# A change to a kernel

A Trainium2 kernel in raw Bass. Each change is traced through the code before it is run; then its result is given, and at the end why.

## The inputs

From the reference program:

~~~python
D_MODEL = 1024
BATCH = 1
SEQ = 1024
DEPTH = 1
D_MIX = D_MODEL
D_SGU = D_MIX // 2
SGU_GROUPS = 4
SGU_GROUP_DIM = D_SGU // SGU_GROUPS
CHUNK = 128
N_HEADS = 8
HEAD_DIM = (D_MIX - D_SGU) // N_HEADS
N_KV_HEADS = 2
GQA_GROUP = N_HEADS // N_KV_HEADS
ROT_DIM = HEAD_DIM // 4
ROPE_THETA = 500000.0
IDX_HEADS = 8
IDX_DIM = 64
TOPK_MAX = 256
Q_BLOCK = 128
D_FF = 4 * D_MODEL
EPS = 1e-6
COL_SIZES = (D_SGU, D_SGU,
             N_HEADS * HEAD_DIM,
             N_KV_HEADS * HEAD_DIM,
             N_KV_HEADS * HEAD_DIM,
             IDX_HEADS * IDX_DIM,
             IDX_DIM,
             IDX_HEADS)
D_IN = sum(COL_SIZES)
_first_inputs = first_inputs
_narrow_inputs = first_inputs
RWKV_WIDTH = D_MODEL // 2
RWKV_HEAD = 64
RWKV_HEADS = RWKV_WIDTH // RWKV_HEAD
DECAY_LORA = 64
AAA_LORA = 64
GATE_LORA = 128
LNX_EPS = 64e-5
DECAY_SCALE = math.exp(-0.5)
SSM_WIDTH = D_MODEL // 2
SSM_GROUP = 16
SSM_GROUPS = SSM_WIDTH // SSM_GROUP
SSM_STATE = 64
def setup_inputs(seed=0):
    out = dict(first_inputs(seed))
    for name, value in second_inputs(seed + 1).items():
        if name != "x":
            out[name + "_2"] = value
    return out
def setup_inputs(seed=0):
    import zlib
    import numpy as np
    out = dict(_drawn_inputs(seed))
    spreads = {}
    factors = {}
    for name, (base, spread) in spreads.items():
        noise = np.random.default_rng([zlib.crc32(name.encode()), seed]).standard_normal(out[name].shape)
        drawn = base * np.exp(spread * noise) if base else spread * noise
        out[name] = __import__('jax').numpy.asarray(drawn.astype(out[name].dtype))
    for name, factor in factors.items():
        out[name] = (out[name] * factor).astype(out[name].dtype)
    return out
~~~

## The kernel

This version passes the check below. Parts that the changes do not touch are left out, as marked.

~~~python
from contextlib import ExitStack
import numpy as np
import concourse.bass as bass
from concourse import mybir
P = 128
S = 1024
D = 1024
HALF = 512
KT = D // P
NT = S // P
D_SGU = 512
HEADS = 8
# ... lines 13 to 25 left out
DECAY_SCALE = float(np.exp(-0.5))
# ... lines 27 to 61 left out
        self.sem = nc.alloc_semaphore(name) if ctx is None else ctx.enter_context(nc.semaphore(name))
# ... lines 63 to 66 left out
    def __init__(self, of, base, every=1):
        self.sem, self.of, self.base, self.every = of.sem, of, base, every
    def at(self, count):
        return self.of.n + self.base + self.every * count
class Core:
# ... lines 72 to 75 left out
        self.psum = ctx.enter_context(nc.psum_tensor("psum", [P, 8, HALF], F32))
# ... lines 77 to 104 left out
    def sbuf(self, ctx, name, shape, dt=F32):
# ... lines 106 to 108 left out
        turn, self.ring_turn = self.ring_turn, self.ring_turn + 1
# ... lines 110 to 120 left out
    def flag(self, name):
        if self.passing is None:
            return Signal(self.nc, self.ctx, name)
        self.passing.append(Signal(self.nc, None, name))
        return self.passing[-1]
# ... lines 126 to 132 left out
    def col(self, name, t=0, n=1):
        at = COL_AT[name][0] + t
        return self.cols[:, at:at + n]
    def const(self, name):
        at, n = CONST_AT[name]
# ... lines 138 to 140 left out
        self.eng, self.of, self.n = eng, of, of.n
# ... lines 142 to 145 left out
    def wait(self, n=None):
# ... lines 147 to 151 left out
    sem, value = chain
# ... lines 153 to 169 left out
def rms_norm(nc, K, ctx, src, tiles, out, gain, bias=None, add=None, size=None, eps="eps",
             side=None, store=None):
    size = size or tiles * P
    with ExitStack() as ctx:
        sq = K.sbuf(ctx, "squares", [P, 2, S])
        odd = K.sbuf(ctx, "odd_squares", [P, S])
        root = K.sbuf(ctx, "root", [P, S])
        pairs = tiles // 2
# ... lines 178 to 277 left out
def opening(nc, K, x, of, cos, sin, room, w_val):
    LATER = 2 * KT
    FIRST_BY_PE, ALTERNATE = KT + 1, 3
    psum = K.psum
    with ExitStack() as ctx:
# ... lines 283 to 285 left out
        part, row, sq = room[:, 0, :], room[0:1, 1, :], room[:, 2:4, :]
# ... lines 287 to 294 left out
        _, after = K.turn_of_ring()
        by_pe = [s for s in range(FIRST_BY_PE, LATER) if (s - FIRST_BY_PE) % 2 == 0 or s > FIRST_BY_PE + 2 * (ALTERNATE - 1)]
        by_dve = [s for s in range(LATER) if s not in by_pe]
        at = {}
# ... lines 299 to 305 left out
        with nc.Block() as block:
# ... lines 307 to 363 left out
            def _(dve):
# ... lines 365 to 377 left out
                def scale(t):
                    dve.wait_ge(K.root_ready.sem, root0 + 2)
                    c.step(dve.tensor_tensor(out=x[:, t, :], in0=x[:, t, :], in1=root, op=ALU.mult))
# ... lines 381 to 442 left out
def rotated_product(nc, K, x, parts, rot, cos, sin, room, val, w_idx, w_val):
# ... lines 444 to 446 left out
    psum = K.psum
    used0, loaded0 = K.slab_used.n + RING, [f.n for f in K.slab_loaded]
    ahead, after = K.turn_of_ring()
    assert ahead
    with ExitStack() as ctx:
# ... lines 452 to 464 left out
        def wait_used(eng, t):
            eng.wait_ge(K.slab_used.sem, used0 + t + 1)
        with nc.Block() as block:
# ... lines 468 to 522 left out
            def _(act):
                for k in range(KT):
                    round_tile(act, K, k, x, high)
                for t in range(N):
# ... lines 527 to 529 left out
                    act.activation(rot[:, t, :], two(2 * (t % 2)), ACT.Copy).then_inc(K.acc_free.sem, 1)
# ... lines 531 to 591 left out
SCORED = [7, 6, 5, 4, 3, 2]
SIGNED = 2
HALF_ULP = 2.0 ** -24 * (1 + 2.0 ** -20)
def index_scores(nc, K, rot, w_idx, score, bits):
    QI, KI, BANKS, RELUS = 5, 9, 4, 3
    steps = [(b, h) for b in SCORED for h in range(HEADS)]
    with ExitStack() as ctx:
        relu = K.sbuf(ctx, "relu_scores", [P, RELUS, S])
        scores_ready, relu_done, score_added, causal_done = (
            K.flag(n).sem for n in ("scores_ready", "relu_done", "score_added", "causal_done"))
        psum = K.psum
        def keys(bank, n):
            if n <= HALF:
                return psum[:, bank, 0:n]
            return psum[:, bank:bank + 2, :].rearrange("p b f -> p (b f)")[:, 0:n]
        with nc.Block() as block:
# ... lines 608 to 642 left out
            def _(pool):
# ... lines 644 to 652 left out
                for a, b in enumerate(SCORED):
                    pool.wait_ge(score_added, HEADS * (a + 1))
# ... lines 655 to 658 left out
def select_and_gate(nc, K, parts, merged, score, bits, rot, found):
# ... lines 660 to 668 left out
    ahead, after = K.turn_of_ring()
    assert ahead
    with ExitStack() as ctx:
# ... lines 672 to 693 left out
        gated_squared = K.sq_ready
# ... lines 695 to 698 left out
        (slab_rounded, slab_split, token_ready, token_gelued, gate_gelued, squared, mean_made, power_set, inverted, normed, mask_made,
         mix_ready, mix_biased, test_made, signs_counted, narrow_folded) = (K.flag(n).sem for n in (
# ... lines 701 to 705 left out
        with nc.Block() as block:
# ... lines 707 to 716 left out
            def _(pe):
# ... lines 718 to 792 left out
                for t, squares in enumerate(gated_squares):
                    pe.wait_ge(gated_squared.sem, gated_squared.n + t + 1)
# ... lines 795 to 798 left out
            def _(act):
# ... lines 800 to 818 left out
                def round_slab(slot):
                    act.wait_ge(K.slab_loaded[slot].sem, loaded0[slot] + 16)
                    act.activation(w_high[:, slot, :], K.ring[:, slot, :], ACT.Copy).then_inc(slab_rounded, 1)
                def round_half(t):
                    act.wait_ge(K.slab_used.sem, used0 + RING + 2)
                    act.wait_ge(K.slab_loaded[t].sem, loaded0[t] + 32)
                    act.activation(half_of(t, w_high), K.ring[:, t, 0:HALF], ACT.Copy).then_inc(slab_rounded, 1)
                def count_signs(i):
                    act.wait_ge(test_made, i + 1)
                    for j in range(SIGNED):
# ... lines 829 to 831 left out
                        act.activation(signs[:, j, 0:(b + 1) * P], score[:, score_at(b):score_at(b + 1)], ACT.Sign,
                                       scale=side[:, j:j + 1], bias=test[:, j:j + 1].bitcast(F32),
# ... lines 834 to 850 left out
                for t, squares in enumerate(gated_squares):
                    act.wait_ge(K.pool_done.sem, pool0 + 2 * t + 2)
                    act.activation(squares, zu[:, t, :], ACT.Square).then_inc(gated_squared.sem, 1)
            @block.gpsimd
            def _(pool):
# ... lines 856 to 877 left out
                def invert(n):
                    pool.wait_ge(squared, n + 1)
                    pool.tensor_scalar(ms[:, n, :], ms[:, n, :], 1.0 / P, EPS, op0=ALU.mult, op1=ALU.add).then_inc(mean_made, 1)
                    pool.wait_ge(mean_made, n + 1)
                    pool.wait_ge(power_set, 1)
                    pool.tensor_tensor(out=ms[:, n, :], in0=ms[:, n, :], in1=power[:].broadcast_to([P, 4]), op=ALU.pow) \
                        .then_inc(inverted, 1)
                def scale(n):
                    pool.wait_ge(inverted, n + 1)
                    z = zv[:, n, :].rearrange("p (g f) -> p g f", g=4)
                    pool.tensor_tensor(out=z, in0=z, in1=ms[:, n, :].unsqueeze(2).broadcast_to([P, 4, P]), op=ALU.mult) \
                        .then_inc(normed, 1)
                def gated(m):
# ... lines 891 to 894 left out
                pool.memset(power[:], -0.5).then_inc(power_set, 1)
# ... lines 896 to 898 left out
                GATED = {26: (0, 1), 29: (2, 3)}
# ... lines 900 to 920 left out
            def _(dve):
                c = Chain(dve, K.dve_done)
                def add_bias(m):
# ... lines 924 to 927 left out
                    dve.scalar_tensor_tensor(
                        out=mixed[m].rearrange("p (n t) -> p n t", n=4),
                        in0=K.psum[:, m, :].rearrange("p (n t) -> p n t", n=4), scalar=K.col("g_sgu_v", g),
# ... lines 931 to 933 left out
                def keys(j):
                    b = SCORED[j]
                    return score[:, score_at(b):score_at(b + 1)]
                def count_above(j, limit, op=ALU.is_ge):
                    if counted[j % 2]:
                        c.wait(counted[j % 2])
                    counted[j % 2] = c.step(dve.tensor_scalar(
                        above[:, j % 2, 0:(SCORED[j] + 1) * P], keys(j), limit, None, op0=op, op1=ALU.add,
# ... lines 942 to 947 left out
                def count_folded(i):
                    dve.wait_ge(narrow_folded, FOLDS * (folded.index(i) + 1))
# ... lines 950 to 963 left out
                def add_mod_bias():
                    dve.wait_ge(K.pe_done.sem, pe0 + 1)
                    c(dve.tensor_tensor(out=K.mod[:, 16:48], in0=K.psum[:, 7, 0:32], in1=K.col("b_ada", 16, 32),
                                        op=ALU.add))
                    dve.scalar_tensor_tensor(out=K.mod[:, 32:40], in0=K.mod[:, 32:40], scalar=1.0,
                                             in1=K.col("g_pre_ffn", 0, 8), op0=ALU.add, op1=ALU.mult)
                    for first, gain in ((16, "g_post_mix"), (40, "g_post_ffn")):
                        ins = dve.tensor_tensor(out=K.mod[:, first:first + 8], in0=K.mod[:, first:first + 8],
                                                in1=K.col(gain, 0, 8), op=ALU.mult)
# ... lines 973 to 996 left out
                for i in range(31):
# ... lines 998 to 1001 left out
                    for m in BIASED.get(i, ()):
# ... lines 1003 to 1032 left out
    K.pe_done.n += 1
    K.sq_ready.n += len(GATED_SQUARES)
    mod_made.n += 1
    K.slab_used.n += slabs
    for f in K.slab_loaded:
        f.n += 32
def attend(nc, K, rot, val, never, found, out, gated):
    Q, KK = 0, 4
# ... lines 1041 to 1052 stand in the diff
        equal, rank = K.sbuf(ctx, "equal", [P, S]), K.sbuf(ctx, "rank", [P, S])
        count, need = K.sbuf(ctx, "count", [P, 1]), K.sbuf(ctx, "ties_needed", [P, 1])
        turned = K.sbuf(ctx, "p_turned_sbuf", [P, 2, NT, 2, 4, P])
        low = K.sbuf(ctx, "minus_max", [P, 2, HEADS])
        total = K.sbuf(ctx, "exp_sum", [P, SUMS, HEADS])
        y_t = K.sbuf(ctx, "y_by_feature", [P, 2, HALF])
        y = K.sbuf(ctx, "y_by_token", [P, 2, HEADS, HD])
        scrap = K.sbuf(ctx, "square_out", [P, HEADS * HD])
# ... lines 1061 to 1073 stand in the diff
        def keys(bank, n):
            if n <= HALF:
# ... lines 1076 to 1092 stand in the diff
            if i >= 2 * HEADS:
                eng.wait_ge(pv_ready, i // HEADS - 1)
        with nc.Block() as block:
            @block.gpsimd
            def _(pool):
                for h in range(2):
                    half = gated[:, 3, h * HALF:(h + 1) * HALF]
# ... lines 1100 to 1105 stand in the diff
                    pool.wait_ge(mean_made, a + 1)
                    pool.tensor_tensor(out=m, in0=m, in1=power[:], op=ALU.pow).then_inc(inverted, 1)
            @block.tensor
            def _(pe):
                def logits(p):
                    pair = (2 * p, 2 * p + 1)
                    b = steps[2 * p][0]
                    n = (b + 1) * P
# ... lines 1114 to 1124 stand in the diff
                                mm.then_inc(logits_ready, 1)
                def turn(i):
                    b = steps[i][0]
                    pe.wait_ge(exp_done, i + 1)
                    for half in range(1 if b < 4 else 2):
                        n = bank_of[(i, half)]
                        if n >= 2:
                            wait_copied(pe, n - 2)
                        for k in range(4 * half, min(b + 1, 4 * half + 4)):
                            mm = pe.transpose(psum[:, TURNED + n % 2, (k % 4) * P:(k % 4 + 1) * P],
                                              logit[:, i % COPIES, k * P:(k + 1) * P], K.const("ident"))
                        mm.then_inc(p_turned, 1)
                def values(a, part):
                    b = order[a]
                    if part == 0:
                        n = last_bank[HEADS * (a + 1) - 1]
                        wait_copied(pe, n - 1)
                        wait_copied(pe, n)
                        if a >= 2:
                            pe.wait_ge(y_stored, a - 1)
                    for k in range(part * (b + 1) // 4, (part + 1) * (b + 1) // 4):
                        for g in range(2):
                            mm = pe.matmul(psum[g * HD:(g + 1) * HD, VALUES + a % 2, :], val[:, k, g * HD:(g + 1) * HD],
                                           turned[:, a % 2, k, g].rearrange("p j t -> p (j t)"),
                                           start=(k == 0), stop=(k == b), skip_group_check=True)
                    if part == 3:
                        mm.then_inc(pv_ready, 1)
                def by_token(a):
                    pe.wait_ge(y_evicted, a + 1)
                    for j in range(4):
                        mm = pe.transpose(psum[:, VALUES + a % 2, j * P:(j + 1) * P], y_t[:, a % 2, j * P:(j + 1) * P],
                                          K.const("ident"))
                    mm.then_inc(y_by_token, 1)
                def turn_y(a):
                    pe.wait_ge(y_scaled, a + 1)
                    flat = y[:, a % 2].rearrange("p h d -> p (h d)")
                    for j in range(4):
                        mm = pe.transpose(psum[:, VALUES + a % 2, j * P:(j + 1) * P], flat[:, j * P:(j + 1) * P],
                                          K.const("ident"))
                    mm.then_inc(y_turned, 1)
                def sum_gated():
                    pe.wait_ge(gated_squared.sem, gated_squared.n + 1)
                    for h in range(2):
                        mm = pe.matmul(psum[:, GATED_SUM + h, :], K.const("ones"), gated_squares[:, h * HALF:(h + 1) * HALF],
                                       start=False, stop=True)
                    mm.then_inc(gated_summed.sem, 1)
                for p in range(pairs + 5):
                    if p < pairs:
# ... lines 1173 to 1198 stand in the diff
                    b, u = steps[i]
                    a, n = i // HEADS, (b + 1) * P
                    act.wait_ge(logits_masked, i + 1)
                    if u == 0 and a >= SUMS:
                        act.wait_ge(y_made, a - SUMS + 1)
                    act.activation(logit[:, i % COPIES, 0:n], logit[:, i % COPIES, 0:n], ACT.Exp, scale=-1.0,
                                   bias=low[:, a % 2, u:u + 1], accum_out=total[:, a % SUMS, u:u + 1]) \
                        .then_inc(exp_done, 1)
                def evict(a):
                    act.wait_ge(pv_ready, a + 1)
                    act.activation(y_t[:, a % 2, :], psum[:, VALUES + a % 2, :], ACT.Copy).then_inc(y_evicted, 1)
                def mean_square(a):
                    act.wait_ge(y_made, a + 1)
                    if a:
                        act.wait_ge(y_squared, a)
                    act.activation(scrap[:], y[:, a % 2].rearrange("p h d -> p (h d)"), ACT.Square,
                                   accum_out=ms[:, a % 2:a % 2 + 1]).then_inc(y_squared, 1)
                def root_gated():
                    act.wait_ge(gated_summed.sem, gated_summed.n + 1)
                    act.activation(gated_root, psum[:, GATED_SUM:GATED_SUM + 2, :].rearrange("p b f -> p (b f)"), ACT.Ln,
                                   scale=1.0 / D_SGU, bias=K.col("eps")).then_inc(gated_rooted.sem, 1)
                    act.wait_ge(gated_rooted.sem, gated_rooted.n + 1)
                    act.activation(gated_root, gated_root, ACT.Exp, scale=-0.5).then_inc(gated_rooted.sem, 1)
                for i in range(len(steps) + 8):
                    if i < len(steps):
                        exponentials(i)
                    if i == 3:
                        act.wait_ge(K.pool_done.sem, K.pool_done.n + 2)
# ... lines 1227 to 1244 stand in the diff
                selected = []
                c(dve.memset(away[:], AWAY))
                def select(j, part):
                    s, n = never[:, score_at(SCORED[j]):score_at(SCORED[j] + 1)], (SCORED[j] + 1) * P
                    found_j, same, at = found[:, j:j + 1].bitcast(F32), equal[:, 0:n], rank[:, 0:n]
                    if part == 0:
                        c(dve.tensor_scalar(above[:, 0:n], s, found_j, None, op0=ALU.is_gt, op1=ALU.add,
# ... lines 1252 to 1260 left out
                    if part == 4:
                        c(dve.scalar_tensor_tensor(out=s, in0=s, scalar=found_j, in1=same, op0=ALU.is_le, op1=ALU.mult))
                        selected.append(c.n)
                def mask(i):
                    b, u = steps[i]
                    a, n = i // HEADS, (b + 1) * P
                    if u == 0 and b in SCORED:
                        c.wait(selected[a - 1])
# ... lines 1269 to 1275 stand in the diff
                def divide(a):
                    dve.wait_ge(exp_done, HEADS * (a + 1))
                    dve.reciprocal(total[:, a % SUMS, :], total[:, a % SUMS, :]).then_inc(sum_inverted, 1)
                    dve.wait_ge(y_by_token, a + 1)
                    dve.wait_ge(sum_inverted, a + 1)
                    if a >= 2:
                        dve.wait_ge(y_turned, a - 1)
                    dve.tensor_tensor(out=y[:, a % 2], in0=psum[:, VALUES + a % 2, :].rearrange("p (h d) -> p h d", d=HD),
                                      in1=total[:, a % SUMS, :].unsqueeze(2).broadcast_to([P, HEADS, HD]), op=ALU.mult) \
                        .then_inc(y_made, 1)
                def mean(a):
                    m = ms[:, a % 2:a % 2 + 1]
                    dve.wait_ge(y_squared, a + 1)
                    dve.tensor_scalar(m, m, 1.0 / (HEADS * HD), EPS, op0=ALU.mult, op1=ALU.add).then_inc(mean_made, 1)
                def scale(a):
                    m = ms[:, a % 2:a % 2 + 1]
                    dve.wait_ge(inverted, a + 1)
                    flat = y[:, a % 2].rearrange("p h d -> p (h d)")
                    dve.tensor_scalar(flat, flat, m, None, op0=ALU.mult).then_inc(y_scaled, 1)
                def store(a):
                    b = order[a]
                    dve.wait_ge(y_turned, a + 1)
                    dve.tensor_tensor(out=out[:, :, b * P:(b + 1) * P],
# ... lines 1299 to 1335 stand in the diff
def mix_and_ffn(nc, K, x_twin, room_twin, hid_twin, weights, x_from, w_up, w_down, gain, bias, first, x_dram, kept, out=None):
    OUTS, MIX, PAIRS, STEPS = 4, 2 * KT, FT // 2, 56
    SLOTS, REC = 6, 7 * HALF
    x_kept, p1_kept_dram, hid_dram, s2_dram = kept
    ahead, after = K.turn_of_ring()
    assert ahead
    halves = (slice(0, HALF), slice(HALF, S))
    (x, x_operand), (room, room_operand), (hid_b, hid_operand) = x_twin, room_twin, hid_twin
    psum = K.psum
# ... lines 1345 to 1357 left out
    for who, many in SQUARES:
        begin.append(len(takers))
        for _ in range(many):
            counts[who] += 1
            takers.append((who, counts[who]))
# ... lines 1363 to 1368 left out
    order.append(("p3", PAIRS - 1))
    ended = {p: n + 1 for n, p in enumerate(order)}
    steps = [("p1", u) for u in range(8)] + [("p2", u) for u in range(8)] + [("p65", k) for k in range(PAIRS)]
    steps += [("p7", u) for u in range(8)] + [("p4", 0)] + [("p3", u) for u in range(8)] + [("p4", u) for u in range(1, 8)]
    assert len(steps) == STEPS
# ... lines 1374 to 1376 left out
    for n, (what, _) in enumerate(steps):
        w_landed.append((w_landed[n - 3] if n >= 3 else 0) + 16 * W_LOADS[what])
        tiles_by.append((tiles_by[-1] if n else 0) + (2 if what == "p65" else 1) * OUTS)
        w_adds_by.append((w_adds_by[-1] if n else 0) + {"p65": 2, "p7": 1, "p3": 1}.get(what, 0))
    made = [0]
    with ExitStack() as ctx:
        pairs, pairs_operand = K.twin(ctx, "h_half", [P, 2 * KT * HALF])
# ... lines 1384 to 1412 left out
        v2, v3, h12 = [tiles(pairs, 10), tiles(pairs, 11)], tiles(pairs, 12), [tiles(pairs, 13), tiles(pairs, 14)]
# ... lines 1414 to 1419 left out
        written = [flat_h[:, 0:KT * HALF], pairs[:, KT * HALF:2 * KT * HALF]]
# ... lines 1421 to 1451 left out
        def wait(eng, of, count):
            eng.wait_ge(of.sem, of.at(count))
# ... lines 1454 to 1463 left out
        def wait_product(eng, what, i):
            wait(eng, product, ended[what, i])
        def wait_used(eng, n):
            if n < MIX:
                eng.wait_ge(K.slab_used.sem, used0 + n + 1)
            elif n == MIX:
                wait_product(eng, "p1", 0)
            else:
                wait_product(eng, "p2", n - MIX - 1)
        def wait_taken(eng, j):
            who, count = takers[j]
            wait(eng, {"PE": sq_summed, "DVE": acc_added}[who], count)
# ... lines 1476 to 1488 left out
        def wait_record(eng, i):
            if i >= 2:
                wait(eng, record_stored[i % 2], 32 * (i // 2))
# ... lines 1492 to 1500 left out
        with nc.Block() as block:
# ... lines 1502 to 1661 left out
            def _(pe):
# ... lines 1663 to 1687 left out
                def sum_acc(bank, of, count):
                    wait(pe, acc_added, count)
                    sum_of(bank, of).then_inc(summed.sem, 1)
                def sum_squares(bank, group, begins=True):
                    many = SQUARES[group][1]
                    for i in range(many):
                        j = begin[group] + i
                        wait(pe, sq_made, j + 1)
                        sum_of(bank, sq_at(j), begins=begins and i == 0, ends=i == many - 1).then_inc(sq_summed.sem, 1)
# ... lines 1697 to 1713 left out
                def up(what, i):
                    side, slot, of, bank = {
# ... lines 1716 to 1811 left out
            def _(act):
# ... lines 1813 to 1820 left out
                def root(*which):
# ... lines 1822 to 1826 left out
                    for to, _ in which:
                        act.activation(to, to, ACT.Exp, scale=-0.5).then_inc(root_made.sem, 1)
                def round_source(half, k):
                    act.activation(tiles(source[half][0], k), room[:, k, halves[half]], ACT.Copy).then_inc(pair_rounded.sem, 1)
                def round_w(n):
# ... lines 1832 to 1834 left out
                    act.activation(w_high(n), K.ring[:, n % RING, :], ACT.Copy).then_inc(w_rounded.sem, 1)
# ... lines 1836 to 1868 left out
                def keep_p1(m):
# ... lines 1870 to 1874 left out
                    act.activation(tiles(stage, m % 2), up_bank(m), ACT.Copy).then_inc(p1_kept.sem, 1)
# ... lines 1876 to 1884 left out
                def round_term(of, count):
                    if count:
                        wait(act, t_made, count)
                    act.activation(of[0], of[2], ACT.Copy).then_inc(t_rounded.sem, 1)
# ... lines 1889 to 1895 left out
                def seed(i):
                    wait(act, p1_loaded[i % 2], 16 * (i // 2 + 1))
                    act.activation(bank_a(i), p1_back[i % 2], ACT.Copy).then_inc(seeded.sem, 1)
                def round_y(i):
# ... lines 1900 to 1904 left out
                    act.activation(y_high[i % 2], raws[i % 2][:, 4 * HALF:6 * HALF], ACT.Copy).then_inc(y_rounded.sem, 1)
                def round_x(i):
# ... lines 1907 to 1909 left out
                    act.activation(x_high[i % 2], raws[i % 2][:, HALF:4 * HALF], ACT.Copy).then_inc(x_rounded.sem, 1)
# ... lines 1911 to 2139 left out
            def _(dve):
                def rest(high, low, of):
# ... lines 2142 to 2540 left out
def shift_and_features(nc, K, normed, h, parts, parts_dram, decay_dram, gate_dram, mag, s5_dram):
# ... lines 2542 to 2545 left out
    psum = K.psum
# ... lines 2547 to 2551 left out
    ahead, after = K.turn_of_ring()
# ... lines 2553 to 2570 left out
    with ExitStack() as ctx:
# ... lines 2572 to 2582 left out
        M, B = SSM_TILES, BLOCK
        dt, are, small, em, theta, turns, cos, sin, half, t0, t1, nr, ar, ai, rden, cr, ci = (
            buf(n, (P, M)) for n in (
                "dt", "are", "dt_are", "expm1", "theta", "theta_turns", "cos_theta", "sin_theta", "sin_half", "s5_t0",
                "s5_t1", "nr", "abar_re", "abar_im", "rden", "coef_re", "coef_im"))
# ... lines 2588 to 2596 left out
        rest = flat[:, 2 * M * P + 2 * M * PW * 16:]
# ... lines 2598 to 2629 left out
        def banks(n):
# ... lines 2631 to 2638 left out
        with nc.Block() as block:
# ... lines 2640 to 2670 left out
                    done(("before", j, g), dve.tensor_tensor(out=tmp[:, g, :], in0=run[:, g, :], in1=rate[:, g, :],
                                                             op=ALU.subtract))
# ... lines 2673 to 2976 left out
            def _(pe):
# ... lines 2978 to 2993 left out
                def gate_lora(j, g):
                    bank = 4 + (2 * j + g) % 4
# ... lines 2996 to 3058 left out
            def _(act):
# ... lines 3060 to 3097 left out
                def exps(j, g):
                    act.wait_ge(dve_sem, dve_at["before", j, g])
# ... lines 3100 to 3106 left out
                    done(("end", j, g), act.activation(end[:, j, 8 * g:8 * g + 8], run[:, g, CH - 1:HALF:CH], ACT.Exp,
                                                       scale=-DECAY_SCALE))
# ... lines 3109 to 3173 left out
def rwkv_chunks(nc, K, parts_dram, con, decay, y, bonus, gate, room, more_room, u_tokens, u_dram):
    H, LEVELS = HEADS, 4
    with ExitStack() as ctx:
# ... lines 3177 to 3219 left out
        scale = buf("y_scale", (P, W2))
# ... lines 3221 to 3223 left out
        psum = K.psum
# ... lines 3225 to 3231 left out
        def bank_heads(bank, n=HD):
# ... lines 3233 to 3237 left out
        with nc.Block() as block:
# ... lines 3239 to 3252 left out
            def _(pe):
                def scores(n, jj):
                    x = parts[:, n % 2]
                    if jj == 0:
# ... lines 3257 to 3262 left out
                        banks = (6, 7)
                    else:
# ... lines 3265 to 3269 left out
                        banks = (4, 5)
# ... lines 3271 to 3292 left out
                def turn(n, m):
                    bank = 4 + m
                    if m < 2:
                        pe.wait_ge(abde_masked, 4 * n + 3 + m)
                    else:
                        pe.wait_ge(low_masked, n + 1)
                    part = (ALPHA, V_PART, BETA_END, KAPPA_END)[m]
                    if n == 0 and m == 1:
                        pe.wait_ge(first_ends.sem, first_ends.n + 16)
                    for j in range(WT):
                        mm = pe.transpose(psum[:, bank, j * P:(j + 1) * P], parts[:, n % 2, part, j, :],
                                          K.const("ident"))
                    mm.then_inc(turned, 1)
# ... lines 3306 to 3423 left out
                def mean(n):
                    pe.wait_ge(y_made, n + 1)
                    pe.wait_ge(x1_copied, 2 * n + 2)
                    if n >= 1:
                        pe.wait_ge(var_copied, n)
                    pe.matmul(psum[:, 3, :], K.const("head_ones"), y[:, :, tokens(n)], start=True, stop=True) \
                        .then_inc(mean_ready, 1)
# ... lines 3431 to 3500 left out
            def _(act):
# ... lines 3502 to 3516 left out
                def copy_x(n, k):
                    x, ready, done, bank = ((x0, x0_ready, x0_copied, 0), (x1, x1_ready, x1_copied, 2))[k]
# ... lines 3519 to 3581 left out
            def _(dve):
                dve.memset(z[:, 0], 0.0).then_inc(z_made, 1)
                def mask_scores(n, jj):
                    dve.wait_ge(abde_ready, 2 * n + jj + 1)
                    for odd in range(2):
                        bank = ((6, 7), (4, 5))[jj][odd]
# ... lines 3588 to 3755 left out
PW = BLOCK + 1
# ... lines 3757 to 3759 left out
    ahead, after = K.turn_of_ring()
# ... lines 3761 to 3825 left out
def rwkv_output(nc, K, out, y, parts, g_a, gate_dram, s5, s5_dram, u_dram):
    N, B = KT, BLOCK
# ... lines 3828 to 3831 left out
    psum = K.psum
# ... lines 3833 to 3835 left out
    ahead, after = K.turn_of_ring()
    assert ahead
    LOADS = 2 + 2 * B
    with ExitStack() as ctx:
# ... lines 3840 to 3843 left out
        def banks(n):
# ... lines 3845 to 3924 left out
def ssm_blocks(nc, K, s5, u, y):
    mag, table, q, win_t, toeplitz = s5
    N, B, QUADS = SSM_TILES, BLOCK, SSM_TILES // 4
    psum = K.psum
    with ExitStack() as ctx:
# ... lines 3930 to 3935 left out
        (u_turned, u_copied, v_ready, out_ready, out_copied, y_turned, y_made) = (K.flag(n).sem for n in (
            "u_turned", "u_turned_copied", "state_inputs_ready", "outputs_ready", "outputs_copied", "outputs_turned",
            "ssm_y_made"))
        at = {}
# ... lines 3940 to 3942 left out
        with nc.Block() as block:
# ... lines 3944 to 3984 left out
            def _(pe):
# ... lines 3986 to 3994 left out
                def state_inputs(four):
# ... lines 3996 to 3998 left out
                    for o in range(2):
                        bank = 2 * (four % 2) + o
# ... lines 4001 to 4029 left out
                def turn_y(four):
                    pe.wait_ge(out_copied, 2 * four + 2)
                    for half in range(2):
                        if four:
                            pe.wait_ge(y_made, 2 * (four - 1) + half + 1)
                        for i in range(4):
                            of = y_tok[:, four % 2, 4 * half + i].rearrange("p s g c -> p (s g c)")
                            mm = pe.transpose(psum[:, 6 + half, i * P:(i + 1) * P], of, K.const("ident"))
                        mm.then_inc(y_turned, 1)
# ... lines 4039 to 4055 left out
            def _(act):
# ... lines 4057 to 4069 left out
                def make_y(four):
                    for half in range(2):
                        act.wait_ge(y_turned, 2 * four + half + 1)
                        by_token = y[:, four, :].rearrange("p (b m) -> p m b", m=B)
# ... lines 4074 to 4083 left out
def combine(nc, K, ya, yb, ys, gate, gate_dram):
# ... lines 4085 to 4091 left out
    psum = K.psum
    weights = [K.dram["w_glu"][n // 2 + KT * (n % 2)] for n in range(N)]
    ahead, after = K.turn_of_ring()
# ... lines 4095 to 4099 left out
    with ExitStack() as ctx:
# ... lines 4101 to 4104 left out
        gated, mixed, half_ready, half_passed = (K.flag(n).sem for n in (
# ... lines 4106 to 4222 left out
def build(nc, dram):
    with ExitStack() as ctx:
        K = Core(nc, ctx, dram)
        full, narrow = KT * P, WT * P
        K.ring_order = [
            (dram["w_ada"], full), (dram["w_rot"], full), (dram["w_v"], full),
            (dram["w_out"], full), ([dram["w_shift"][t] for t in SHIFT_ORDER], full), (dram["w_u2"], full),
            (dram["w_rwkv_proj"], narrow), ([dram["w_glu"][n // 2 + KT * (n % 2)] for n in range(2 * KT)], narrow),
            (dram["w_out2"], full),
        ]
        K.passing = []
# ... lines 4234 to 4279 left out
        with ExitStack() as sm:
            y = K.sbuf(sm, "y", [P, WT, S])
            with ExitStack() as rw:
                M = SSM_TILES
# ... lines 4284 to 4320 left out
        at, n = CONST_AT[name]
# ... lines 4322 to 4334 left out
def lay_out(x):
# ... lines 4336 to 4356 left out
    def by_token(w):
        return np.ascontiguousarray(w.reshape(KT, P, -1).transpose(1, 0, 2))
# ... lines 4359 to 4375 left out
        at = R_AT[name][0] + i * m.shape[1]
# ... lines 4377 to 4414 left out
    name, shape = _OUT
# ... lines 4416 to 4419 left out
~~~

## The check

Each version is built for the chip and then run in the instruction-level simulator with its race detector on. The run must end, and the outputs must be finite and agree with the reference within bounds. A version can fail by a data race, a semaphore race, a deadlock, NaN or inf, wrong values, a read of memory that it has not written, or a refusal by the build. The simulator fills memory that was never written with NaN and refuses most reads of bytes that still belong to an earlier tile. The race detector takes semaphore waits and drains, with what follows from them, as order. Queue order serves between TensorE's matmuls and transposes, except in the row-tile case below; on another engine it does not order a compute instruction's write after an earlier compute instruction's read, whatever the distance. It also counts as data races, when nothing orders them, two engines on one PSUM bank and 32-partition quadrant, reads included; two matmuls from different row tiles of one tiling mode into one bank and quadrant; and two Pool instructions in which different Q7 cores both read or both write the same 16 partitions, the cores being counted from each operand's start partition. A wait on an engine's compute instruction covers its earlier compute instructions. Most reads of SBUF or PSUM bytes last written under another tensor's name are refused, padding included.

## Change 1, to the kernel above

~~~diff
--- before.py
+++ after.py
@@ -1041,12 +1041,22 @@
     LOGITS, TURNED, VALUES = 4, 2, 0
     COPIES, SUMS = 4, 4
     order = [1] + SCORED + [0]
-    GATED = (42, 44, 46, 50)
     steps = [(b, u) for b in order for u in range(HEADS)]
     pairs = len(steps) // 2
+    EVICT, DIVIDE, SQUARE, MEAN, SCALE, STORE = 18, 19, 19, 20, 21, 23
+    BY_TOKEN, TURN_Y, VALUES_FROM = 9, 11, 5
     banks = [(i, half) for i, (b, _) in enumerate(steps) for half in range(1 if b < 4 else 2)]
     bank_of = {step: n for n, step in enumerate(banks)}
     last_bank = [max(n for n, (of, _) in enumerate(banks) if of == i) for i in range(len(steps))]
+    def copier(n):
+        i, half = banks[n]
+        return int(i % 2 and (half == 1 or steps[i][0] < 4))
+    copied_by = [sum(copier(m) == copier(n) for m in range(n + 1)) for n in range(len(banks))]
+    def due(at, first, every):
+        a, rest = divmod(at - first, every)
+        if rest or not 0 <= a < NT - 1:
+            return ()
+        return (a, NT - 1) if a == NT - 2 else (a,)
     with ExitStack() as ctx:
         logit = rot[:, 5:5 + COPIES, :]
         above = K.sbuf(ctx, "above", [P, S], mybir.dt.uint8)
@@ -1061,13 +1071,13 @@
         ms = K.sbuf(ctx, "mean_square", [P, 2])
         power = K.sbuf(ctx, "power", [P, 1])
         away = K.sbuf(ctx, "away", [P, 1])
-        (logits_ready, logits_masked, exp_done, p_turned, p_copied_even, p_copied_odd, pv_ready, y_evicted, y_by_token,
-         sum_inverted, y_made, y_squared, mean_made, inverted, y_scaled, y_turned, y_stored, power_set) = (K.flag(n).sem for n in (
-             "logits_ready", "logits_masked", "exp_done", "p_turned", "p_copied_even", "p_copied_odd", "pv_ready",
+        (logits_ready, logits_masked, exp_done, p_turned, copied_by_act, copied_by_dve, pv_ready, y_evicted, y_by_token,
+         sum_inverted, y_made, y_squared, mean_made, inverted, y_scaled, y_turned, y_stored, power_set, gain_taken) = (K.flag(n).sem for n in (
+             "logits_ready", "logits_masked", "exp_done", "p_turned", "p_copied_by_act", "p_copied_by_dve", "pv_ready",
              "y_evicted", "y_by_token", "sum_inverted", "y_made", "y_squared", "y_mean_made", "y_inverted", "y_scaled",
-             "y_turned", "y_stored", "power_set"))
+             "y_turned", "y_stored", "power_set", "gated_gain_taken"))
         psum = K.psum
-        p_copied = (p_copied_even, p_copied_odd)
+        p_copied = (copied_by_act, copied_by_dve)
         gated_squares = turned[:, 1].rearrange("p k g j t -> p (k g j t)")[:, 0:S]
         gated_root = rot[:, 9, :]
         gated_squared, gated_summed, gated_rooted, gated_normed = K.sq_ready, K.sq_used, K.root_ready, K.scaled
@@ -1076,17 +1086,25 @@
                 return psum[:, bank, 0:n]
             return psum[:, bank:bank + 2, :].rearrange("p b f -> p (b f)")[:, 0:n]
         def wait_copied(eng, n):
-            eng.wait_ge(p_copied[n % 2], n // 2 + 1)
+            eng.wait_ge(p_copied[copier(n)], copied_by[n])
         def turned_bank(n):
             i, half = banks[n]
             b, u = steps[i]
             k, width = 4 * half, min(4, b + 1 - 4 * half)
             return (turned[:, (i // HEADS) % 2, k:k + width, u % 2, u // 2, :],
                     psum[:, TURNED + n % 2, 0:width * P].rearrange("p (k t) -> p k t", t=P))
-        def copies_of(i, odd):
+        def copies_of(i, who):
             if not 0 <= i < len(steps):
                 return []
-            return [n for n in range(bank_of[(i, 0)], last_bank[i] + 1) if n % 2 == odd]
+            return [n for n in range(bank_of[(i, 0)], last_bank[i] + 1) if copier(n) == who]
+        def logit_banks(i):
+            if steps[i][0] < 4:
+                return [LOGITS + i % 4]
+            return [LOGITS + 2 * (i % 2), LOGITS + 2 * (i % 2) + 1]
+        bank_user, masked_first = {}, []
+        for i in range(len(steps)):
+            masked_first.append(max([bank_user.get(bank, -1) + 1 for bank in logit_banks(i)]))
+            bank_user.update((bank, i) for bank in logit_banks(i))
         def wait_turned(eng, n):
             i = banks[n][0]
             eng.wait_ge(p_turned, n + 1)
@@ -1100,6 +1118,16 @@
                     pool.tensor_tensor(out=half, in0=out[:, 0, h * HALF:(h + 1) * HALF], in1=half, op=ALU.mult) \
                         .then_inc(K.pool_done.sem, 1)
                 pool.memset(power[:], -0.5).then_inc(power_set, 1)
+                for t in range(4):
+                    if t == 3:
+                        pool.wait_ge(gated_squared.sem, gated_squared.n + 1)
+                    pool.tensor_scalar(gated[:, t, :], gated[:, t, :], K.col("g_out_sgu", t), None, op0=ALU.mult) \
+                        .then_inc(gain_taken, 1)
+                pool.wait_ge(gated_rooted.sem, gated_rooted.n + 2)
+                for t in range(4):
+                    pool.wait_ge(gain_taken, t + 1)
+                    pool.tensor_tensor(out=gated[:, t, :], in0=gated[:, t, :], in1=gated_root, op=ALU.mult) \
+                        .then_inc(gated_normed.sem, 1)
                 pool.wait_ge(power_set, 1)
                 for a in range(NT):
                     m = ms[:, a % 2:a % 2 + 1]
@@ -1114,11 +1142,11 @@
                     for lo in range(0, n, HALF):
                         w = min(HALF, n - lo)
                         for i in pair:
-                            if lo == 0 and i >= 2:
-                                pe.wait_ge(logits_masked, i - 1)
+                            if lo == 0 and masked_first[i]:
+                                pe.wait_ge(logits_masked, masked_first[i])
                             u = steps[i][1]
                             rows = slice((u % 2) * HD, (u % 2 + 1) * HD)
-                            mm = pe.matmul(psum[:, LOGITS + 2 * (i % 2) + lo // HALF, 0:w],
+                            mm = pe.matmul(psum[:, logit_banks(i)[lo // HALF], 0:w],
                                            rot[rows, Q + u // 2, b * P:(b + 1) * P], rot[rows, KK, lo:lo + w],
                                            start=True, stop=True)
                             if lo + w == n:
@@ -1173,26 +1201,23 @@
                         logits(p)
                     if p < 4:
                         K.stay_busy(pe, LOGITS + 1, 3)
-                    if p == 6:
+                    if 1 <= p <= pairs:
+                        turn(2 * p - 2)
+                    if p == VALUES_FROM:
                         pe.wait_ge(gated_rooted.sem, gated_rooted.n + 1)
-                    if 6 <= p < pairs + 2:
-                        values((p - 6) // 4, (p - 6) % 4)
+                    if VALUES_FROM <= p <= pairs:
+                        values((p - VALUES_FROM) // 4, (p - VALUES_FROM) % 4)
                     if p == pairs + 1:
                         for part in range(4):
                             values(NT - 1, part)
                     if 1 <= p <= pairs:
-                        turn(2 * p - 2)
                         turn(2 * p - 1)
                     if p == 2:
                         sum_gated()
-                    if 10 <= p <= pairs + 2 and p % 4 == 2:
-                        by_token((p - 10) // 4)
-                    if p == pairs + 2:
-                        by_token(NT - 1)
-                    if 12 <= p <= pairs + 4 and p % 4 == 0:
-                        turn_y((p - 12) // 4)
-                    if p == pairs + 4:
-                        turn_y(NT - 1)
+                    for a in due(p, BY_TOKEN, 4):
+                        by_token(a)
+                    for a in due(p, TURN_Y, 4):
+                        turn_y(a)
             @block.scalar
             def _(act):
                 def exponentials(i):
@@ -1227,18 +1252,14 @@
                         act.activation(gated_squares, gated[:, 3, :], ACT.Square).then_inc(gated_squared.sem, 1)
                     if i == 8:
                         root_gated()
-                    for n in copies_of(i - 2, 1):
+                    for n in copies_of(i - 1, 0):
                         to, of = turned_bank(n)
                         wait_turned(act, n)
-                        act.activation(to, of, ACT.Copy).then_inc(p_copied_odd, 1)
-                    if i >= 20 and i % HEADS == 4:
-                        evict(i // HEADS - 2)
-                        if i > len(steps):
-                            evict(NT - 1)
-                    if i >= 21 and i % HEADS == 5:
-                        mean_square(i // HEADS - 2)
-                        if i > len(steps):
-                            mean_square(NT - 1)
+                        act.activation(to, of, ACT.Copy).then_inc(copied_by_act, 1)
+                    for a in due(i, EVICT, HEADS):
+                        evict(a)
+                    for a in due(i, SQUARE, HEADS):
+                        mean_square(a)
             @block.vector
             def _(dve):
                 c = Chain(dve, K.dve_done)
@@ -1269,7 +1290,7 @@
                     dve.wait_ge(logits_ready, i + 1)
                     if i >= COPIES:
                         dve.wait_ge(p_turned, last_bank[i - COPIES] + 1)
-                    dve.tensor_tensor_reduce(out=logit[:, i % COPIES, 0:n], in0=keys(LOGITS + 2 * (i % 2), n),
+                    dve.tensor_tensor_reduce(out=logit[:, i % COPIES, 0:n], in0=keys(logit_banks(i)[0], n),
                                              in1=never[:, score_at(b):score_at(b + 1)], scale=-HD ** -0.5,
                                              scalar=3.0e38, op0=ALU.add, op1=ALU.min,
                                              accum_out=low[:, a % 2, u:u + 1]).then_inc(logits_masked, 1)
@@ -1299,37 +1320,25 @@
                                       in0=psum[:, VALUES + a % 2, :].rearrange("p (j t) -> p j t", t=P),
                                       in1=K.col("g_out_attn", 0, 4).unsqueeze(2).broadcast_to([P, 4, P]),
                                       op=ALU.mult).then_inc(y_stored, 1)
-                def norm_gated(t):
-                    dve.wait_ge(gated_rooted.sem, gated_rooted.n + 2)
-                    dve.scalar_tensor_tensor(out=gated[:, t, :], in0=gated[:, t, :], scalar=K.col("g_out_sgu", t),
-                                             in1=gated_root, op0=ALU.mult, op1=ALU.mult).then_inc(gated_normed.sem, 1)
                 for i in range(len(steps) + 10):
-                    if i < len(steps):
+                    if i < len(steps) and i % 2 == 0:
                         mask(i)
+                        mask(i + 1)
+                    if i % 2:
+                        for n in copies_of(i - 2, 1):
+                            to, of = turned_bank(n)
+                            wait_turned(dve, n)
+                            dve.tensor_copy(to, of).then_inc(copied_by_dve, 1)
                     if i // HEADS < len(SCORED):
                         select(i // HEADS, i % HEADS)
-                    for n in copies_of(i - 2, 0):
-                        to, of = turned_bank(n)
-                        wait_turned(dve, n)
-                        dve.tensor_copy(to, of).then_inc(p_copied_even, 1)
-                    if i >= 21 and i % HEADS == 5:
-                        divide(i // HEADS - 2)
-                        if i > len(steps):
-                            divide(NT - 1)
-                    if i >= 22 and i % HEADS == 6:
-                        mean(i // HEADS - 2)
-                        if i > len(steps):
-                            mean(NT - 1)
-                    if i >= 23 and i % HEADS == 7:
-                        scale(i // HEADS - 2)
-                        if i > len(steps):
-                            scale(NT - 1)
-                    if i >= 25 and i % HEADS == 1:
-                        store(i // HEADS - 3)
-                        if i > len(steps) + HEADS:
-                            store(NT - 1)
-                    if i in GATED:
-                        norm_gated(GATED.index(i))
+                    for a in due(i, DIVIDE, HEADS):
+                        divide(a)
+                    for a in due(i, MEAN, HEADS):
+                        mean(a)
+                    for a in due(i, SCALE, HEADS):
+                        scale(a)
+                    for a in due(i, STORE, HEADS):
+                        store(a)
                 K.dve_done.n = c.n
         for f, n in ((gated_squared, 1), (gated_summed, 1), (gated_rooted, 2), (gated_normed, 4), (K.pool_done, 2)):
             f.n += n
~~~

### Trace

1. Hunks in order.
- Constants: `GATED` goes. EVICT 18, DIVIDE 19, SQUARE 19, MEAN 20, SCALE 21, STORE 23, BY_TOKEN 9, TURN_Y 11 and VALUES_FROM 5 come, with `copier`, `copied_by` and `due`.
- Flags: two copy flags are renamed by engine and `gain_taken` is added.
- `wait_copied` and `copies_of` now go by engine. `logit_banks` chooses the PSUM banks for logits; `bank_user` and `masked_first` give the count of masks that PE waits for.
- Pool: gain and root products on `gated`, moved from DVE.
- PE logits: bank and wait change.
- PE main loop: `turn(2p-2)` moves ahead of `values`, which starts at p=5; `by_token` and `turn_y` use `due`.
- ACT and DVE loops: copies split by `copier`, schedule by `due`.
- DVE: masks come in pairs at even i, and `norm_gated` is removed.

2. Shapes. `order` is [1,7,6,5,4,3,2,0], so there are 64 steps and 32 pairs. One turned bank per step for i=0..7 (n=0..7), two for i=8..39 (n=8..71), one for i=40..63 (n=72..95).

3. Do the waits in `values(a, 0)` cover every copy? They are on n and n-1 of step 8a+7. For b<4, n is odd-step (DVE) and n-1 is the even step 8a+6 (ACT). For b>=4, n is half 1 (DVE) and n-1 is half 0 (ACT). Both counters are therefore waited at their latest value. `copied_by[n]` counts the same engine's copies up to n, and `copies_of` issues them in rising n. Covered.

4. Can `turn` overwrite a bank still being read? Bank `TURNED + n % 2` was last read by copy n-2, and `wait_copied(pe, n - 2)` names that copy's engine. For n=9 it is n=7, step 7, on DVE. The next reader waits for p_turned n+1, so ACT and DVE never share the bank unordered.

5. Does the pairing of masks deadlock? DVE at iteration 2q needs logits(q) and turn(2q-3), both in PE's p<=q work ahead of turn(2q-2). PE's turn(2q-1) needs, at b<4, DVE's copy of step 2q-3, issued at iteration 2q-1, before mask(2q). For q=4: DVE iteration 8 needs logits(4) and turn(5) from p=3. PE p=5 needs copy n=7 from DVE iteration 9, which follows only on logits(4). No cycle.

6. Tail: `due(33, 9, 4)` gives a=6, so (6, 7), after `values(7)` at p=33. `due(35, 11, 4)` gives (6, 7), and p runs to 36. ACT evicts (6, 7) at i=66 and squares them at 67; its loop ends at 71. DVE stores (6, 7) at 71, and its loop ends at 73. All eight blocks are served.

7. Values banks: `values(a, 0)` at p=5+4a waits y_stored a-1. Store(a-2) is at DVE iteration 7+8a and needs turn_y(a-2) at p=3+4a, earlier on PE. By_token(a) at p=9+4a needs evict at ACT 18+8a, whose preceding copy is of step 17+8a half 0, turned at p=9+4a before `by_token`. Consistent.

8. Pool: `gated[:, 3]` is scaled in place only after gated_squared n+1, so ACT's Square has read it. Each product waits gain_taken t+1 and gated_rooted n+2. ACT's two rooting steps come at i=8, and PE's sum at p=2. All operands are SBUF, legal for GpSimd. The removed DVE wait on gated_rooted is restated there.

9. Logit banks. LOGITS is 4. Before, step i wrote from bank 4+2*(i%2): with b=1 (n=256, one bank) only banks 4 and 6 in steps 0..7. Now `return [LOGITS + i % 4]` for b<4 gives steps 0..7 banks 4,5,6,7,4,5,6,7. `masked_first`: steps 0..3 give 0; step 4 gives 1; step 5 gives 2; step 8 takes banks 4 and 5, users 4 and 5, gives 6; step 9 gives 8. Back at step 40: bank 4, user 38, gives 39; step 41: bank 5, also 39; step 42: bank 6, user 39, gives 40. Among logits alone the reuse is sound.

10. Does anything else write those banks? The unchanged PE lines are `if p < 4:` and `K.stay_busy(pe, LOGITS + 1, 3)`, directly after `logits(p)`. The body of `stay_busy` is left out, but its arguments are the PE queue, a bank number, 5, and a count. The limit p<4 is the span i<8, in which the old layout left bank 5 unused; at p=4, b=7 needs both banks of each pair. So it issues filler TensorE instructions into bank 5.

11. Trip p=0: PE writes step 0 to bank 4 and step 1 to bank 5, each incrementing logits_ready (to 2). PE then issues the filler into bank 5 with no printed wait on logits_masked; the first such wait is at step 4. DVE runs mask(0), then mask(1), which waits only `dve.wait_ge(logits_ready, 2)` and reads `keys(logit_banks(1)[0], 256)`, bank 5, all partitions. The filler follows that increment, so the wait does not cover it. Nothing orders DVE's read of bank 5 against the PE writes.

12. Repeats: the fillers at p=1 also meet mask(1), and step 5 at p=2 meets the same. The PSUM page of the Trainium skill says a TensorE write and a VectorE access in the same bank and quadrant collide even at different columns, so a narrow filler would not escape. The filler may also replace step 1's logits, giving wrong values, but the race detector meets the missing order first.

13. Weighing: copies, schedule, Pool and tail hold. The fault is the stale filler bank, met at the first pair. Its only uncertainty is the unprinted body of `stay_busy`. The forecast is a data race on PSUM bank 5 between PE's filler and DVE's mask of step 1, ahead of wrong values.

Verdict before the run: it fails with a data race (chance of passing: 6 in 100).

### Result

The version failed with a data race.

~~~text
PsumBankConflict: PSUM bank conflict (core 0): DVE READ(psum) and the earlier PE WRITE(psum) both use PSUM bank 5, partitions 0-31, and nothing orders them: the earlier instruction is PE instruction #1082 and engine DVE is only synchronized with PE instructions through #1074.
Prior Instruction I-3616 :  PE Matmult out=[dt.float32@psum_set+2560:[[4096, 128], [1, 128]]] in=[dt.float32@consts_set:[[640, 128], [1, 128]], dt.float32@consts_set:[[640, 128], [1, 128]]] start_tensor_calc=True stop_tensor_calc=True tile_size=(128, 128) tile_position=(0, 0) 
Current Instruction I-4761 : DVE TENSOR_TENSOR_REDUCE_ADD_MIN wait:S[logits_ready]>=2 out=[dt.float32@q_k_qi_ki_set+6144:[[10240, 128], [1, 256]], dt.float32@minus_max_set+1:[[16, 128], [1, 1]]] in=[dt.float32@psum_set+2560:[[4096, 128], [1, 256]], dt.float32@score_set+128:[[4608, 128], [1, 256]], 300000000000000000000000000000000000000, -0.125] isa_opcode=174 verify=True op_name=TENSOR_TENSOR_REDUCE_ADD_MIN rd1_en=True subdim=0 shape=CustomDveShape.TTSS imm2=0.0 row=1 perf_max=0 stateful=False 
~~~

## Trying a fix

Steps 10 and 11 find this fault: PE #1082 is the filler that `K.stay_busy(pe, LOGITS + 1, 3)` puts into bank 5 (`psum_set+2560`). DVE's `mask(1)` knows PE only through #1074. The filler needs the next pair's bank, behind that pair's `masked_first` wait.

~~~diff
--- before.py
+++ after.py
@@ -1201,5 +1201,7 @@
                         logits(p)
                     if p < 4:
-                        K.stay_busy(pe, LOGITS + 1, 3)
+                        if masked_first[2 * p + 2]:
+                            pe.wait_ge(logits_masked, masked_first[2 * p + 2])
+                        K.stay_busy(pe, logit_banks(2 * p + 2)[0], 3)
                     if 1 <= p <= pairs:
                         turn(2 * p - 2)
~~~

Fillers take banks 6, 4, 6, 4 behind waits for 0, 1, 3 and 6 masks. Earlier readers are done, and the next reader waits for logits written after the filler. The waits repeat ones that `logits(p + 1)` makes and need only masks of pairs already issued, so no cycle appears. Full-array fillers share banks with row-tiled logits, as bank 5 did at `p` 4. The main risk left is a fault elsewhere that the conflict hid. Chance of passing: 86 in 100.

The patched version passed the check.

The run confirms that no conflict is left in the check; the patched version was not run on a chip. The patch cures the fault and keeps the fillers and the new logit banks. It gives up a little overlap: at `p` 3 the filler and `turn(4)` now also wait for `mask(5)`. "Needs the next pair's bank" is too strict: fillers could also go ahead of `logits(p)`, in its first bank behind its wait.

## Why change 1 failed

Two engines may not use one PSUM bank and 32-partition quadrant without an order between them. This comes from the stated check and the Trainium skill's PSUM page, which gives `PSUM_COLLISION` and wrong read data on trn2. Before the change `LOGITS + 2 * (i % 2)` kept steps 0 to 7 off the filler's bank 5; `LOGITS + i % 4` puts steps 1 and 5 into it. The filler can also overwrite step 1's logits. A chip would be harmed when the accesses overlap or the filler lands first (not run).

The trace in hindsight. The trace's forecast was right. Step 11 decided it, on step 10's reading of the bank argument.

Step 5 is false in "which follows only on logits(4)": DVE's copy n=7 also waits `p_turned` 8, from turn(7) at p=4. That is still before p=5.

Step 7 is false in "whose preceding copy is of step 17+8a half 0" for later blocks. At a=3, 4 and 5 that step is 41, 49 or 57, odd with b<4, so `copier` gives it to DVE; at a=6 step 65 does not exist.

Steps 10 and 11 rested on the left-out body of `stay_busy`. The message settles that doubt: it writes 128 columns of bank 5 from constants. The patched version passed, so no second fault stood behind this one in the check.

To carry over. When a change remaps PSUM banks, list every other user of each newly used bank, including filler matmuls given a fixed bank number, and check that each is ordered against every new user of that bank on another engine.
